# Rework of the first-block loading, the three RMS norms and layer norm's variance sum, the conv/pool order and the final eviction in a decoder-layer kernel

A Trainium2 kernel in Tile, reviewed for correctness before it was run.

## The reference

~~~python
import jax, jax.numpy as jnp
from jax import lax
import numpy as np
D_MODEL = 2048
BATCH = 1
SEQ = 256
DEPTH = 1
DEC_BATCH = 8
DEC_SEQ = 4
PAST_LEN = 2048
PAGE_SIZE = 128
D_MIX = D_MODEL
D_CONV = D_MIX // 2
N_CONV_HEADS = 4
D_POOL = D_MIX - D_CONV
N_POOL_GROUPS = 4
POOL_GROUP_W = D_POOL // N_POOL_GROUPS
POOL_WINDOWS = (2, 4, 8, 16)
POOL_MAX = 16
CONV_W = 31
D_FF = 4 * D_MODEL
D_IN = 2 * D_CONV + D_POOL
EPS = 1e-6
kernel_name = "hymba_style_conformer_conv_multiscale_pool_decoder_step"
def rmsnorm(x, g):
    xf = x.astype(jnp.float32)
    y = xf * lax.rsqrt(jnp.mean(xf * xf, axis=-1, keepdims=True) + EPS)
    return (y * g.astype(jnp.float32)).astype(x.dtype)
def layernorm(x, g, b):
    xf = x.astype(jnp.float32)
    mu = jnp.mean(xf, axis=-1, keepdims=True)
    var = jnp.mean(jnp.square(xf - mu), axis=-1, keepdims=True)
    y = (xf - mu) * lax.rsqrt(var + EPS)
    return (y * g.astype(jnp.float32) + b.astype(jnp.float32)).astype(x.dtype)
def depthwise_causal_conv(u_ext, w, b):
    c = u_ext.shape[-1]
    y = lax.conv_general_dilated(
        u_ext, w[:, None, :].astype(u_ext.dtype), window_strides=(1,), padding="VALID",
        dimension_numbers=("NWC", "WIO", "NWC"), feature_group_count=c)
    return y + b
def multiscale_pool(z_ext, pos0):
    bsz, L, _ = z_ext.shape
    H = POOL_MAX - 1
    T = L - H
    zf = z_ext.astype(jnp.float32).reshape(bsz, L, N_POOL_GROUPS, POOL_GROUP_W)
    cs = jnp.concatenate([jnp.zeros_like(zf[:, :1]), jnp.cumsum(zf, axis=1)], axis=1)
    win = jnp.array(POOL_WINDOWS, dtype=jnp.int32)
    hi = H + 1 + jnp.arange(T, dtype=jnp.int32)
    lo = hi[:, None] - win[None, :]
    g_idx = jnp.arange(N_POOL_GROUPS)[None, :]
    s = cs[:, hi] - cs[:, lo, g_idx]
    pos = pos0 + jnp.arange(T, dtype=jnp.int32)
    cnt = jnp.minimum(win[None, :], pos[:, None] + 1).astype(jnp.float32)
    d = s / cnt[None, :, :, None] - zf[:, H:]
    return d.astype(z_ext.dtype)
def trunk_layer(x, hist_conv, hist_pool, pos0, norm1_g, w_in, b_in, conv_w, conv_b,
                ln_g, ln_b, pool_w, pool_scale, w_out, norm2_g, w_ff1, w_ff2):
    bsz, T, _ = x.shape
    h = rmsnorm(x, norm1_g)
    proj = jnp.einsum("btd,de->bte", h, w_in) + b_in
    a, gate, z = proj[..., :D_CONV], proj[..., D_CONV:2 * D_CONV], proj[..., 2 * D_CONV:]
    u = a * jax.nn.sigmoid(gate)
    u_ext = jnp.concatenate([hist_conv.astype(u.dtype), u], axis=1)
    c = jax.nn.silu(layernorm(depthwise_causal_conv(u_ext, conv_w, conv_b), ln_g, ln_b))
    z_ext = jnp.concatenate([hist_pool.astype(z.dtype), z], axis=1)
    d = multiscale_pool(z_ext, pos0)
    p = jnp.einsum("btgc,gce->btge", d, pool_w).reshape(bsz, T, D_POOL) * pool_scale
    mix = jnp.concatenate([c, p], axis=-1)
    x = x + jnp.einsum("btm,md->btd", mix, w_out)
    h2 = rmsnorm(x, norm2_g)
    f = jnp.square(jax.nn.relu(jnp.einsum("btd,df->btf", h2, w_ff1)))
    x = x + jnp.einsum("btf,fd->btd", f, w_ff2)
    return x, u_ext[:, -(CONV_W - 1):], z_ext[:, -(POOL_MAX - 1):]
def setup_inputs(seed: int = 0) -> dict:
    key = jax.random.key(seed)
    ks = jax.random.split(key, 20)
    n = jax.random.normal
    f32 = jnp.float32
    return {
        "x_prompt": n(ks[0], (BATCH, SEQ, D_MODEL), f32),
        "x_sample": n(ks[1], (DEC_BATCH, DEC_SEQ, D_MODEL), f32),
        "state_conv": 0.5 * n(ks[2], (DEPTH, DEC_BATCH, CONV_W - 1, D_CONV), f32),
        "state_pool": n(ks[3], (DEPTH, DEC_BATCH, POOL_MAX - 1, D_POOL), f32),
        "norm1_g": 1.0 + 0.02 * n(ks[4], (DEPTH, D_MODEL), f32),
        "w_in": n(ks[5], (DEPTH, D_MODEL, D_IN), f32) * D_MODEL ** -0.5,
        "b_in": 0.02 * n(ks[6], (DEPTH, D_IN), f32),
        "conv_w": n(ks[7], (DEPTH, CONV_W, D_CONV), f32) * CONV_W ** -0.5,
        "conv_b": 0.02 * n(ks[8], (DEPTH, D_CONV), f32),
        "ln_g": 1.0 + 0.02 * n(ks[9], (DEPTH, D_CONV), f32),
        "ln_b": 0.02 * n(ks[10], (DEPTH, D_CONV), f32),
        "pool_w": n(ks[11], (DEPTH, N_POOL_GROUPS, POOL_GROUP_W, POOL_GROUP_W), f32) * POOL_GROUP_W ** -0.5,
        "pool_scale": 1.0 + 0.1 * n(ks[12], (DEPTH, D_POOL), f32),
        "w_out": n(ks[13], (DEPTH, D_MIX, D_MODEL), f32) * D_MIX ** -0.5,
        "norm2_g": 1.0 + 0.02 * n(ks[14], (DEPTH, D_MODEL), f32),
        "w_ff1": n(ks[15], (DEPTH, D_MODEL, D_FF), f32) * D_MODEL ** -0.5,
        "w_ff2": n(ks[16], (DEPTH, D_FF, D_MODEL), f32) * D_FF ** -0.5,
        "norm_f": 1.0 + 0.02 * n(ks[17], (D_MODEL,), f32),
    }
def reference(x_prompt, x_sample, state_conv, state_pool, norm1_g, w_in, b_in, conv_w, conv_b,
              ln_g, ln_b, pool_w, pool_scale, w_out, norm2_g, w_ff1, w_ff2, norm_f):
    xp, xs = x_prompt, x_sample
    conv_p, pool_p, conv_s, pool_s = [], [], [], []
    zc = jnp.zeros((BATCH, CONV_W - 1, D_CONV), x_prompt.dtype)
    zp = jnp.zeros((BATCH, POOL_MAX - 1, D_POOL), x_prompt.dtype)
    for l in range(DEPTH):
        params = (norm1_g[l], w_in[l], b_in[l], conv_w[l], conv_b[l], ln_g[l], ln_b[l],
                  pool_w[l], pool_scale[l], w_out[l], norm2_g[l], w_ff1[l], w_ff2[l])
        xp, cp, pp = trunk_layer(xp, zc, zp, 0, *params)
        xs, cs_, ps_ = trunk_layer(xs, state_conv[l], state_pool[l], PAST_LEN, *params)
        conv_p.append(cp); pool_p.append(pp); conv_s.append(cs_); pool_s.append(ps_)
    y_prompt = rmsnorm(xp, norm_f)
    y_sample = rmsnorm(xs, norm_f)
    new_conv_prompt = jnp.stack(conv_p, axis=0)
    new_pool_prompt = jnp.stack(pool_p, axis=0)
    new_conv_sample = jnp.stack(conv_s, axis=0)
    new_pool_sample = jnp.stack(pool_s, axis=0)
    return (y_prompt, y_sample, new_conv_prompt, new_pool_prompt, new_conv_sample, new_pool_sample)
_drawn_inputs = setup_inputs
def setup_inputs(seed=0):
    import zlib
    import numpy as np
    out = dict(_drawn_inputs(seed))
    spreads = {}
    factors = {'conv_b': 3.792, 'ln_g': 6.448, 'ln_b': 7.948, 'norm2_g': 3.435, 'norm_f': 2.812}
    for name, (base, spread) in spreads.items():
        noise = np.random.default_rng([zlib.crc32(name.encode()), seed]).standard_normal(out[name].shape)
        drawn = base * np.exp(spread * noise) if base else spread * noise
        out[name] = __import__('jax').numpy.asarray(drawn.astype(out[name].dtype))
    for name, factor in factors.items():
        out[name] = (out[name] * factor).astype(out[name].dtype)
    return out
~~~

## The kernel before

This version passed the check below.

~~~python
import itertools
from contextlib import ExitStack, contextmanager
import concourse.bass as bass
import concourse.tile as tile
from concourse import mybir
from concourse._compat import with_exitstack
from concourse.masks import make_identity
F32 = mybir.dt.float32
F32R = mybir.dt.float32r
AF = mybir.ActivationFunctionType
ALU = mybir.AluOpType
AX = mybir.AxisListType
PSUM = bass.MemoryType.PSUM
P = 128
D = 2048
SEQ = 256
NB, NS = 8, 4
T = SEQ + NB * NS
TB = T // 3
DC = DP = 1024
DFF = 8192
CW = 31
CH = CW - 1
PH = 15
EPS = 1e-6
KT = D // P
N8 = DC // P
WINDOWS = (2, 4, 8, 16)
FCH = 2048
US = CH + NS
UO = CH + SEQ
UL = UO + NB * US
ZS = PH + NS
ZO = PH + SEQ
ZL = ZO + NB * ZS
LATER = 1000000
CONVS, POOLS = (2, 3, 4, 5, 6, 7), (3, 2, 1, 0)
GROUPS = (3, 2, 1, 0)
def weight_blocks():
    def w_in(*cols):
        return [("w_in", r, cols) for r in range(0, D, 1024)]
    a, b = [w_in(i * P, DC + i * P) for i in range(2)]
    yield from (a[0], b[0], a[1], b[1])
    for i in CONVS:
        yield from w_in(i * P, DC + i * P)
    for g in POOLS:
        yield from w_in(2 * DC + 2 * g * P, 2 * DC + (2 * g + 1) * P)
    yield "pool_w", 0, (0, P)
    for r in (DC, 0):
        for c in range(0, D, 256):
            yield "w_out", r, (c, c + P)
    for ch in range(0, DFF, FCH):
        for c in range(ch, ch + FCH, 256):
            for r in range(0, D, 1024):
                yield "w_ff1", r, (c, c + P)
        for c in range(0, D, 256):
            for r in range(ch, ch + FCH, 1024):
                yield "w_ff2", r, (c, c + P)
VEC = (("norm1_g", 16), ("b_in", 24), ("conv_b", 8), ("ln_g", 8), ("ln_b", 8), ("pool_scale", 8), ("norm2_g", 16), ("norm_f", 16))
OFF, NV = {}, 0
for _k, _n in VEC:
    OFF[_k] = NV
    NV += _n
CWO = NV
NV += N8 * CW
@with_exitstack
def trunk_kernel(ctx: ExitStack, tc: tile.TileContext, io):
    nc = tc.nc
    const = ctx.enter_context(tc.tile_pool(name="const", bufs=1))
    rowp = ctx.enter_context(tc.tile_pool(name="rowp", bufs=4))
    wraw = ctx.enter_context(tc.tile_pool(name="wraw", bufs=6))
    wspl = ctx.enter_context(tc.tile_pool(name="wspl", bufs=4))
    actp = ctx.enter_context(tc.tile_pool(name="actp", bufs=40))
    tmpp = ctx.enter_context(tc.tile_pool(name="tmpp", bufs=6))
    prdp = ctx.enter_context(tc.tile_pool(name="prdp", bufs=1))
    acc = ctx.enter_context(tc.tile_pool(name="acc", bufs=4, space=PSUM))
    cvp = ctx.enter_context(tc.tile_pool(name="cvp", bufs=2, space=PSUM))
    msp = ctx.enter_context(tc.tile_pool(name="msp", bufs=2, space=PSUM))
    seen = {}
    def nm(s):
        seen[s] = seen.get(s, 0) + 1
        return f"{s}{seen[s]}"
    @contextmanager
    def later(by=LATER):
        tc.cur_priority += by
        yield
        tc.cur_priority -= by
    def row(name):
        return rowp.tile([P, T], F32, name=nm(name), tag="row")
    def act(name, **kw):
        return actp.tile([P, T], F32R, name=nm(name), **(kw or {"tag": "act"}))
    def tmp(name, n=T, tag="tmp", bufs=6):
        return tmpp.tile([P, n], F32, name=nm(name), tag=tag, bufs=bufs)
    def ms(name, n=512):
        return msp.tile([P, n], F32, name=nm(name), tag="ms", padded_shape=[P, 512])
    def bank(name, pool=acc, tag="ac"):
        return pool.tile([P, 512], F32, name=nm(name), tag=tag)
    def bank2():
        return [bank("ac") for _ in range(2)]
    def f32(t):
        return t[:].bitcast(F32)
    def samples(ap, n):
        return ap.rearrange("p (b t) -> p b t", t=n)
    def windows(ap, *dims):
        return bass.AP(ap.tensor, ap.offset, [ap.ap[0], *dims])
    vec = const.tile([P, NV], F32, name="vec")
    xT = const.tile([P, KT, T], F32, name="xT")
    uz = const.tile([P, N8 * (UL + ZL)], F32, name="uz")
    u_all = uz[:, 0 : N8 * UL].rearrange("p (k t) -> p k t", t=UL)
    z_all = uz[:, N8 * UL :].rearrange("p (k t) -> p k t", t=ZL)
    squares = uz[:, 0 : KT * T].rearrange("p (k t) -> p k t", t=T)
    def v(key, j):
        return vec[:, OFF[key] + j : OFF[key] + j + 1]
    next_block = itertools.count(4)
    def raw_tile():
        return wraw.tile([P, 4, 256], F32, name=nm("wr"), tag="wr")
    def load():
        src = io["w"][next(next_block)]
        raws = []
        for h in range(2):
            raw = raw_tile()
            nc.sync.dma_start(raw, src[:, 4 * h : 4 * h + 4, :])
            raws.append(raw)
        return raws
    def load_first(c, cuts=((0, 2),)):
        raw = raw_tile()
        to = raw[:].rearrange("p (b k) n -> p b k n", b=2)
        src = io["w"][2 * (c // 4) : 2 * (c // 4) + 2].rearrange("b p k n -> p b k n")
        for k0, k1 in cuts:
            nc.sync.dma_start(xT[:, 2 * c + k0 : 2 * c + k1, :], io["xT"][:, 2 * c + k0 : 2 * c + k1, :])
            at = 2 * (c % 4)
            nc.sync.dma_start(to[:, :, k0:k1, :], src[:, :, at + k0 : at + k1, :])
        return raw
    nc.scalar.dma_start(vec[:, 0:CWO], io["vec"][:, 0:CWO])
    first_raw = [load_first(0, ((0, 1), (1, 2)))]
    for c in range(1, 6):
        first_raw.append(load_first(c))
    nc.sync.dma_start(vec[:, CWO:NV], io["vec"][:, CWO:NV])
    for c in range(6, 8):
        first_raw.append(load_first(c))
    ones = const.tile([P, P], F32, name="ones")
    nc.vector.memset(ones, 1.0)
    avg = const.tile([P, P], F32, name="avg")
    nc.vector.memset(avg, 1.0 / DC)
    few = const.tile([P, 1], F32, name="few")
    def load_table(func, src):
        nc.scalar.activation(few[: src.shape[0], :], src, func)
    load_table(AF.Sqrt, ones[:, 0:1])
    warm = ms("warm")
    for j in range(12):
        nc.tensor.matmul(warm[:, 0:P], ones, ones, start=True, stop=True)
    ident = const.tile([TB, TB], F32, name="ident")
    make_identity(nc, ident)
    rise = const.tile([P, 4, PH], F32, name="rise")
    for g, w in enumerate(WINDOWS):
        for t in range(w - 1):
            nc.gpsimd.memset(rise[:, g, t : t + 1], w / (t + 1))
    def token_sums(parts, pt):
        for j in range(3):
            for n, t in enumerate(parts):
                nc.tensor.matmul(pt[:TB, j : j + 1], t[:, j * TB : (j + 1) * TB], ones[:, 0:1], start=n == 0, stop=n == len(parts) - 1)
    def rsqrt_rows(parts, scale, after=None):
        pt = ms("pt", 3)
        token_sums(parts, pt)
        st = const.tile([TB, 4, 3], F32, name=nm("st"))
        s = [st[:, n, :] for n in range(4)]
        nc.vector.tensor_scalar(s[0], pt[:TB, 0:3], scale, EPS, op0=ALU.mult, op1=ALU.add)
        nc.scalar.activation(s[1], s[0], AF.Sqrt)
        if after is not None:
            load_table(after, s[1][:, 0:1])
        nc.vector.reciprocal(s[2], s[1])
        nc.vector.tensor_tensor(s[3], s[2], s[2], op=ALU.mult)
        nc.vector.scalar_tensor_tensor(out=s[3], in0=s[3], scalar=-0.5, in1=s[0], op0=ALU.mult, op1=ALU.mult)
        nc.vector.scalar_tensor_tensor(out=s[2], in0=s[3], scalar=1.5, in1=s[2], op0=ALU.add, op1=ALU.mult)
        dg = tmp("dg")
        nc.vector.tensor_tensor(
            dg[:TB, :].rearrange("p (j t) -> p j t", t=TB),
            ident[:, None, :].to_broadcast([TB, 3, TB]),
            s[2][:, :, None].to_broadcast([TB, 3, TB]),
            op=ALU.mult,
        )
        pr = ms("pr")
        nc.tensor.matmul(pr[:, :T], ones[:TB, :], dg[:TB, :], start=True, stop=True)
        return pr
    def split(raw, eng, cuts=((0, 4),)):
        hi = wspl.tile([P, 4, 256], F32R, name=nm("whi"), tag="whi")
        lo = wspl.tile([P, 4, 256], F32R, name=nm("wlo"), tag="wlo")
        for a, b in cuts:
            nc.scalar.copy(hi[:, a:b, :], raw[:, a:b, :])
            eng.tensor_tensor(lo[:, a:b, :], raw[:, a:b, :], hi[:, a:b, :].bitcast(F32), op=ALU.subtract)
        return hi, lo
    def product(bank, rhs, w, first, last):
        (xh, xl), (wh, wl), b = rhs, w, bank[:, :T]
        nc.tensor.matmul(b, wh, xh, start=first, stop=False)
        nc.tensor.matmul(b, wh, xl, start=False, stop=False)
        nc.tensor.matmul(b, wl, xh, start=False, stop=last)
    def gemm(banks, rhs, m_outer=False):
        n = len(rhs)
        get = ready.pop()
        order = [(k, m) for k in range(n) for m in range(len(banks))]
        if m_outer:
            order.sort(key=lambda km: km[1])
        for k, m in order:
            product(banks[m], rhs[k], get(k, m), k == 0, k == n - 1)
        ready.extend(itertools.islice(weights, 1))
    korder = [2 * g + m for g in GROUPS for m in range(2)]
    def halves(parts, at=lambda k: k):
        def get(k, m):
            k = at(k)
            return tuple(t[:, k % 4, m * P : (m + 1) * P] for t in parts[k // 4])
        return get
    def weight_groups():
        V, G = nc.vector, nc.gpsimd
        for _ in range(len(CONVS) + len(POOLS)):
            yield halves([split(raw, G) for _ in range(2) for raw in load()])
        parts = [split(raw, G) for raw in load()]
        for g in GROUPS:
            yield halves(parts, lambda k, g=g: 2 * g + k)
        for _ in range(8):
            yield halves([split(raw, G) for raw in load()], lambda k: korder[k])
        for _ in range(8):
            yield halves([split(raw, V) for raw in load()])
        for _ in range(2 * DFF // 256):
            yield halves([split(raw, V) for _ in range(2) for raw in load()])
    weights = weight_groups()
    ready = []
    hx = []
    first_banks = bank2() + [bank("cv", cvp, "cv") for _ in range(2)]
    for c in range(8):
        pair = []
        for k in range(2 * c, 2 * c + 2):
            hh, hl = act("hh"), act("hl")
            nc.scalar.activation(hh, xT[:, k, :], AF.Copy, scale=v("norm1_g", k))
            nc.vector.scalar_tensor_tensor(out=hl, in0=xT[:, k, :], scalar=v("norm1_g", k), in1=f32(hh), op0=ALU.mult, op1=ALU.subtract)
            pair.append((hh, hl))
        raw = first_raw[c]
        if c == 0:
            hi = wspl.tile([P, 4, 256], F32R, name=nm("whi"), tag="whi")
            lo = wspl.tile([P, 4, 256], F32R, name=nm("wlo"), tag="wlo")
            views = [t[:].rearrange("p (b k) n -> p b k n", b=2) for t in (raw, hi, lo)]
            for k in range(2):
                r, h, l = [t[:, :, k, :] for t in views]
                nc.scalar.copy(h, r)
                nc.vector.tensor_tensor(l, r, h.bitcast(F32), op=ALU.subtract)
        else:
            hi, lo = split(raw, nc.vector if c < 5 else nc.gpsimd)
        nc.scalar.activation(squares[:, 2 * c : 2 * c + 2, :], xT[:, 2 * c : 2 * c + 2, :], AF.Square)
        def lhs(t, k, m):
            return t[:, 2 * (m // 2) + k, (m % 2) * P : (m % 2 + 1) * P]
        for k0, k1 in ((0, 1), (1, 2)) if c == 0 else ((0, 2),):
            for w, x in ((hi, 0), (hi, 1), (lo, 0)):
                for k in range(k0, k1):
                    for m in range(4):
                        nc.tensor.matmul(
                            first_banks[m][:, :T], lhs(w, k, m), pair[k][x],
                            start=c == 0 and k == 0 and w is hi and x == 0, stop=c == 7 and k == 1 and w is lo,
                        )
        hx += pair
        if c == 3:
            tot = [row("tot")]
            nc.vector.tensor_reduce(tot[0], squares[:, 0:8, :].rearrange("p k t -> p t k"), axis=AX.X, op=ALU.add)
        if c == 7:
            tot.append(row("tot"))
            nc.vector.tensor_reduce(tot[1], squares[:, 8:16, :].rearrange("p k t -> p t k"), axis=AX.X, op=ALU.add)
    ready.extend(itertools.islice(weights, 1))
    rb = row("rb")
    nc.scalar.copy(rb, rsqrt_rows(tot, 1.0 / D, AF.Sigmoid)[:, :T])
    nc.gpsimd.memset(u_all[:, :, 0:CH], 0.0)
    nc.gpsimd.memset(z_all[:, :, 0:PH], 0.0)
    nc.sync.dma_start(u_all[:, :, UO:UL], io["hist_c"])
    cs = {}
    sum_c = row("sum_c")
    def conv_gates(i, bk):
        up = u_all[:, i, 0:UO]
        us = samples(u_all[:, i, UO:UL], US)
        a, g = bk[0][:, :T], bk[1][:, :T]
        tg = tmp("tg")
        nc.vector.tensor_tensor(g, g, rb, op=ALU.mult)
        nc.vector.tensor_tensor(a, a, rb, op=ALU.mult)
        nc.scalar.activation(tg, g, AF.Sigmoid, bias=v("b_in", 8 + i))
        if i == N8 - 1:
            load_table(AF.Sqrt, tg[:, 0:1])
        for out, a, b in ((up[:, CH:UO], a[:, :SEQ], tg[:, :SEQ]), (us[:, :, CH:US], samples(a[:, SEQ:T], NS), samples(tg[:, SEQ:T], NS))):
            nc.vector.scalar_tensor_tensor(out=out, in0=a, scalar=v("b_in", i), in1=b, op0=ALU.add, op1=ALU.mult)
    def conv_taps(pair):
        with later():
            pc, cw = {}, {}
            for i in pair:
                cs[i] = actp.tile([P, T], F32, name=nm("c"), tag="c", bufs=8)
                pc[i] = cvp.tile([P, SEQ], F32, name=nm("pc"), tag="cv", padded_shape=[P, 512])
                cw[i] = vec[:, CWO + i * CW : CWO + (i + 1) * CW]
                nc.scalar.activation(pc[i], u_all[:, i, 0:SEQ], AF.Identity, bias=v("conv_b", i), scale=cw[i][:, 0:1])
            for i in pair:
                prd = prdp.tile([P, NB, NS, CW], F32, name=nm("prd"), tag="prd")
                src = windows(u_all[:, i, UO:UL], (US, NB), (1, NS), (1, CW))
                nc.gpsimd.tensor_tensor(prd, src, cw[i][:, None, None, :].to_broadcast([P, NB, NS, CW]), op=ALU.mult)
                cso = cs[i][:, SEQ:T]
                nc.vector.tensor_reduce(samples(cso, NS), prd, axis=AX.X, op=ALU.add)
                nc.scalar.activation(cso, cso, AF.Identity, bias=v("conv_b", i))
            for w in range(1, CW):
                for i in pair:
                    dst = pc[i] if w < CW - 1 else cs[i][:, 0:SEQ]
                    nc.vector.scalar_tensor_tensor(out=dst, in0=u_all[:, i, w : w + SEQ], scalar=cw[i][:, w : w + 1], in1=pc[i], op0=ALU.mult, op1=ALU.add)
            for i in pair:
                if i == 0:
                    nc.gpsimd.tensor_copy(sum_c, cs[i])
                else:
                    nc.gpsimd.tensor_tensor(sum_c, sum_c, cs[i], op=ALU.add)
    conv_gates(1, first_banks[2:4])
    conv_gates(0, first_banks[0:2])
    conv_taps((0, 1))
    for i in CONVS:
        bk = bank2()
        gemm(bk, hx)
        if i == 3:
            nc.sync.dma_start(z_all[:, :, ZO:ZL], io["hist_p"])
        conv_gates(i, bk)
        if i % 2:
            conv_taps((i - 1, i))
    dd = {}
    def pool_group(g):
        bk = bank2()
        gemm(bk, hx)
        w = WINDOWS[g]
        for m in range(2):
            i = 2 * g + m
            z = z_all[:, i, :]
            zs = samples(z[:, ZO:ZL], ZS)
            b = bk[m][:, :T]
            nc.vector.tensor_tensor(b, b, rb, op=ALU.mult)
            nc.scalar.activation(z[:, PH:ZO], b[:, 0:SEQ], AF.Identity, bias=v("b_in", 16 + i))
            nc.scalar.activation(zs[:, :, PH:ZS], samples(b[:, SEQ:T], NS), AF.Identity, bias=v("b_in", 16 + i))
            s, step, n = z, 1, w
            if w > 8:
                s, step, n = tmp("s", ZL, "s", 2), 4, w // 4
                nc.vector.tensor_reduce(s[:, 3:ZL], windows(z[:, 0 : ZL - 3], (1, ZL - 3), (1, 4)), axis=AX.X, op=ALU.add)
            at = PH - step * (n - 1)
            nc.vector.tensor_reduce(b[:, 0:SEQ], windows(s[:, at:], (1, SEQ), (step, n)), axis=AX.X, op=ALU.add)
            nc.vector.tensor_reduce(samples(b[:, SEQ:T], NS), windows(s[:, ZO + at :], (ZS, NB), (1, NS), (step, n)), axis=AX.X, op=ALU.add)
            nc.vector.tensor_tensor(b[:, 0 : w - 1], b[:, 0 : w - 1], rise[:, g, 0 : w - 1], op=ALU.mult)
            nc.vector.scalar_tensor_tensor(out=b[:, 0:SEQ], in0=b[:, 0:SEQ], scalar=1.0 / w, in1=z[:, PH:ZO], op0=ALU.mult, op1=ALU.subtract)
            bs = samples(b[:, SEQ:T], NS)
            nc.vector.scalar_tensor_tensor(out=bs, in0=bs, scalar=1.0 / w, in1=zs[:, :, PH:], op0=ALU.mult, op1=ALU.subtract)
            dh, dl = act("dh", tag="p", bufs=16), act("dl", tag="p", bufs=16)
            nc.scalar.copy(dh, b)
            nc.vector.tensor_tensor(dl, b, f32(dh), op=ALU.subtract)
            dd[i] = (dh, dl)
    for g in POOLS:
        pool_group(g)
    with later(2 * LATER):
        nc.sync.dma_start(io["u_out"], u_all[:, :, UO - CH : UL])
        nc.sync.dma_start(io["z_out"], z_all[:, :, ZO - PH : ZL])
    mixp = {}
    for g in GROUPS:
        bk = bank2()
        gemm(bk, [dd[2 * g], dd[2 * g + 1]])
        for m in range(2):
            i = 2 * g + m
            mh, ml = act("ph"), act("pl")
            nc.scalar.activation(mh, bk[m][:, :T], AF.Copy, scale=v("pool_scale", i))
            nc.vector.scalar_tensor_tensor(out=ml, in0=bk[m][:, :T], scalar=v("pool_scale", i), in1=f32(mh), op0=ALU.mult, op1=ALU.subtract)
            mixp[i] = (mh, ml)
    mixc = []
    def norm_begin():
        pmean = ms("pmean")
        nc.tensor.matmul(pmean[:, :T], avg, sum_c, start=True, stop=True)
        ssc = row("ssc")
        for i in range(N8):
            nc.vector.tensor_tensor(cs[i], cs[i], pmean[:, :T], op=ALU.subtract)
            if i == 0:
                nc.scalar.activation(ssc, cs[i], AF.Square)
            else:
                q = bank("q", cvp, "cv")[:, :T]
                nc.scalar.activation(q, cs[i], AF.Square)
                nc.vector.tensor_tensor(ssc, ssc, q, op=ALU.add)
        return ssc
    def norm_end(ssc):
        rl = rsqrt_rows([ssc], 1.0 / DC, AF.Silu)
        for i in range(N8):
            n = tmp("n")
            nc.vector.tensor_tensor(n, cs[i], rl[:, :T], op=ALU.mult)
            mh, ml = act("mh"), act("ml")
            cc = tmp("cc")
            nc.scalar.activation(cc, n, AF.Silu, bias=v("ln_b", i), scale=v("ln_g", i))
            nc.scalar.copy(mh, cc)
            nc.vector.tensor_tensor(ml, cc, f32(mh), op=ALU.subtract)
            mixc.append((mh, ml))
    for g in range(8):
        bk = bank2()
        gemm(bk, [mixp[k] for k in korder])
        for m in range(2):
            nc.vector.tensor_tensor(xT[:, 2 * g + m, :], xT[:, 2 * g + m, :], bk[m][:, :T], op=ALU.add)
        if g == 2:
            ssc = norm_begin()
        if g == 4:
            norm_end(ssc)
    x1 = []
    ss2 = row("ss2")
    for g in range(8):
        bk = bank2()
        gemm(bk, mixc)
        for m in range(2):
            k = 2 * g + m
            xk = xT[:, k, :]
            nc.vector.tensor_tensor(xk, xk, bk[m][:, :T], op=ALU.add)
            kw = {"tag": "p", "bufs": 16} if k < 8 else {"tag": "c", "bufs": 8} if k >= 12 else {}
            ah, al = act("ah", **kw), act("al", **kw)
            nc.scalar.activation(ah, xk, AF.Copy, scale=v("norm2_g", k))
            nc.vector.scalar_tensor_tensor(out=al, in0=xk, scalar=v("norm2_g", k), in1=f32(ah), op0=ALU.mult, op1=ALU.subtract)
            x1.append((ah, al))
            if k == 0:
                nc.scalar.activation(ss2, xk, AF.Square)
            else:
                q2 = bank("q", cvp, "cv")[:, :T]
                nc.scalar.activation(q2, xk, AF.Square)
                nc.vector.tensor_tensor(ss2, ss2, q2, op=ALU.add)
    r2 = row("r2")
    ssf = row("ssf")
    for ch in range(DFF // FCH):
        fx = []
        for g in range(FCH // 256):
            bk = bank2()
            gemm(bk, x1)
            if ch == 0 and g == 0:
                nc.scalar.copy(r2, rsqrt_rows([ss2], 1.0 / D)[:, :T])
            for m in range(2):
                t = tmp("t")
                nc.vector.scalar_tensor_tensor(out=t, in0=bk[m][:, :T], scalar=0.0, in1=r2, op0=ALU.max, op1=ALU.mult)
                f = tmp("f")
                nc.scalar.activation(f, t, AF.Square)
                fh, fl = act("fh"), act("fl")
                nc.scalar.copy(fh, f)
                nc.vector.tensor_tensor(fl, f, f32(fh), op=ALU.subtract)
                fx.append((fh, fl))
        last = ch == DFF // FCH - 1
        for g in range(8):
            bk = bank2()
            gemm(bk, fx, m_outer=last and g == 7)
            for m in range(2):
                k = 2 * g + m
                xk = xT[:, k, :]
                nc.vector.tensor_tensor(xk, xk, bk[m][:, :T], op=ALU.add)
                if last:
                    if k == 0:
                        nc.scalar.activation(ssf, xk, AF.Square)
                    else:
                        qf = tmp("q")
                        nc.scalar.activation(qf, xk, AF.Square)
                        if k < KT - 1:
                            nc.vector.tensor_tensor(ssf, ssf, qf, op=ALU.add)
                    nc.scalar.activation(xk, xk, AF.Copy, scale=v("norm_f", k))
    rf = rsqrt_rows([ssf, qf], 1.0 / D)
    for k0, n in ((0, 1), (1, 2), (3, 4), (7, 4), (11, 3), (14, 2)):
        xk = xT[:, k0 : k0 + n, :]
        nc.vector.tensor_tensor(xk, xk, rf[:, None, :T].to_broadcast([P, n, T]), op=ALU.mult)
        nc.sync.dma_start(io["yT"][:, k0 : k0 + n, :], xk)
def kernel(**inputs):
    import numpy as np
    import concourse.bacc as _bacc
    import concourse.tile as _tile
    from concourse import mybir as _mybir
    from concourse.bass_utils import run_bass_kernel_spmd as _run
    a = {k: np.asarray(x) for k, x in inputs.items()}
    def cols(x):
        return x.reshape(-1, P).T
    def history(x, room):
        h = x.shape[1]
        x = np.pad(x, ((0, 0), (0, NS), (0, 0))).reshape(NB, room, N8, P)
        return x.transpose(3, 2, 0, 1).reshape(P, N8, NB * room)
    def block(name, row, cols):
        w = a[name].reshape(-1, a[name].shape[-1])[row : row + 1024]
        w = np.concatenate([w[:, c : c + P] for c in cols], axis=1)
        return w.reshape(8, P, 256).transpose(1, 0, 2)
    conv_w = a["conv_w"][0].reshape(CW, N8, P).transpose(2, 1, 0).reshape(P, N8 * CW)
    x = np.concatenate([a["x_prompt"].reshape(SEQ, D), a["x_sample"].reshape(NB * NS, D)])
    arrays = {
        "vec": np.concatenate([cols(a[k].reshape(-1)) for k, _ in VEC] + [conv_w], axis=1),
        "xT": x.T.reshape(KT, P, T).transpose(1, 0, 2),
        "hist_c": history(a["state_conv"][0], US),
        "hist_p": history(a["state_pool"][0], ZS),
        "w": np.stack([block(*b) for b in weight_blocks()]),
    }
    arrays = {f"in_{k}": np.ascontiguousarray(x) for k, x in arrays.items()}
    outs = {"yT": (P, KT, T), "u_out": (P, N8, UL - UO + CH), "z_out": (P, N8, ZL - ZO + PH)}
    nc = _bacc.Bacc("TRN2", target_bir_lowering=False, num_devices=1)
    io = {k[3:]: nc.dram_tensor(k, x.shape, _mybir.dt.from_np(x.dtype), kind="ExternalInput").ap() for k, x in arrays.items()}
    for k, shape in outs.items():
        io[k] = nc.dram_tensor(f"out_{k}", shape, F32, kind="ExternalOutput").ap()
    with _tile.TileContext(nc, schedule_with_timeline_sim=True) as tc:
        trunk_kernel(tc, io)
    r = _run(nc, [arrays], core_ids=[0]).results[0]
    y = r["out_yT"].transpose(1, 0, 2).reshape(D, T).T
    def state(x, h):
        x = x.transpose(2, 1, 0).reshape(-1, N8 * P)
        return x[None, None, :h], x[h:].reshape(1, NB, h + NS, N8 * P)[:, :, NS:]
    cp, cs = state(r["out_u_out"], CH)
    pp, ps = state(r["out_z_out"], PH)
    return tuple(np.ascontiguousarray(o) for o in (y[:SEQ].reshape(1, SEQ, D), y[SEQ:].reshape(NB, NS, D), cp, pp, cs, ps))
~~~

## The change

The version shortens the serial stretches around the norms. Each sum of squares is reduced and broadcast by one matmul against `ones` (two into one bank for the final norm), and the reciprocal root with one Newton step is then taken on the whole `[P, T]` row, so no diagonal matrix or second broadcast matmul is needed. The weight load of chunk 1 is cut finer and the input loads are reordered so that the first products start sooner. The pool groups move ahead of the last conv group, and the final norm's sum is threaded into the last product through hooks.

~~~diff
--- before.py
+++ after.py
@@ -3,9 +3,8 @@
 import concourse.bass as bass
 import concourse.tile as tile
 from concourse import mybir
 from concourse._compat import with_exitstack
-from concourse.masks import make_identity
 F32 = mybir.dt.float32
 F32R = mybir.dt.float32r
 AF = mybir.ActivationFunctionType
 ALU = mybir.AluOpType
@@ -15,9 +14,8 @@
 D = 2048
 SEQ = 256
 NB, NS = 8, 4
 T = SEQ + NB * NS
-TB = T // 3
 DC = DP = 1024
 DFF = 8192
 CW = 31
 CH = CW - 1
@@ -33,19 +31,17 @@
 ZS = PH + NS
 ZO = PH + SEQ
 ZL = ZO + NB * ZS
 LATER = 1000000
-CONVS, POOLS = (2, 3, 4, 5, 6, 7), (3, 2, 1, 0)
 GROUPS = (3, 2, 1, 0)
+SEQUENCE = [("conv", i) for i in range(2, 7)] + [("pool", g) for g in GROUPS] + [("conv", 7)]
 def weight_blocks():
     def w_in(*cols):
         return [("w_in", r, cols) for r in range(0, D, 1024)]
     a, b = [w_in(i * P, DC + i * P) for i in range(2)]
     yield from (a[0], b[0], a[1], b[1])
-    for i in CONVS:
-        yield from w_in(i * P, DC + i * P)
-    for g in POOLS:
-        yield from w_in(2 * DC + 2 * g * P, 2 * DC + (2 * g + 1) * P)
+    for kind, i in SEQUENCE:
+        yield from w_in(i * P, DC + i * P) if kind == "conv" else w_in(2 * DC + 2 * i * P, 2 * DC + (2 * i + 1) * P)
     yield "pool_w", 0, (0, P)
     for r in (DC, 0):
         for c in range(0, D, 256):
             yield "w_out", r, (c, c + P)
@@ -107,9 +103,9 @@
     xT = const.tile([P, KT, T], F32, name="xT")
     uz = const.tile([P, N8 * (UL + ZL)], F32, name="uz")
     u_all = uz[:, 0 : N8 * UL].rearrange("p (k t) -> p k t", t=UL)
     z_all = uz[:, N8 * UL :].rearrange("p (k t) -> p k t", t=ZL)
-    squares = uz[:, 0 : KT * T].rearrange("p (k t) -> p k t", t=T)
+    squares = uz[:, N8 * UL : N8 * UL + 8 * T].rearrange("p (n k t) -> p n k t", k=2, t=T)
     def v(key, j):
         return vec[:, OFF[key] + j : OFF[key] + j + 1]
     next_block = itertools.count(4)
     def raw_tile():
@@ -121,68 +117,64 @@
             raw = raw_tile()
             nc.sync.dma_start(raw, src[:, 4 * h : 4 * h + 4, :])
             raws.append(raw)
         return raws
-    def load_first(c, cuts=((0, 2),)):
-        raw = raw_tile()
-        to = raw[:].rearrange("p (b k) n -> p b k n", b=2)
+    first_raw = [raw_tile() for _ in range(8)]
+    def load_x(k, n, eng=nc.sync):
+        eng.dma_start(xT[:, k : k + n, :], io["xT"][:, k : k + n, :])
+    def load_first(c, k0=0, k1=2):
+        to = first_raw[c][:].rearrange("p (b k) n -> p b k n", b=2)
         src = io["w"][2 * (c // 4) : 2 * (c // 4) + 2].rearrange("b p k n -> p b k n")
-        for k0, k1 in cuts:
-            nc.sync.dma_start(xT[:, 2 * c + k0 : 2 * c + k1, :], io["xT"][:, 2 * c + k0 : 2 * c + k1, :])
-            at = 2 * (c % 4)
-            nc.sync.dma_start(to[:, :, k0:k1, :], src[:, :, at + k0 : at + k1, :])
-        return raw
+        at = 2 * (c % 4)
+        nc.sync.dma_start(to[:, :, k0:k1, :], src[:, :, at + k0 : at + k1, :])
     nc.scalar.dma_start(vec[:, 0:CWO], io["vec"][:, 0:CWO])
-    first_raw = [load_first(0, ((0, 1), (1, 2)))]
-    for c in range(1, 6):
-        first_raw.append(load_first(c))
+    load_first(0, 0, 1)
+    load_x(0, 1, nc.scalar)
+    load_x(1, 1)
+    load_first(0, 1, 2)
+    load_x(2, 2)
+    load_first(1, 0, 1)
+    load_first(1, 1, 2)
+    load_x(4, 4)
+    load_first(2)
+    load_x(8, 4)
+    load_first(3)
+    load_x(12, 4)
     nc.sync.dma_start(vec[:, CWO:NV], io["vec"][:, CWO:NV])
-    for c in range(6, 8):
-        first_raw.append(load_first(c))
+    for c in range(4, 8):
+        load_first(c)
+    nc.sync.dma_start(u_all[:, :, UO:UL], io["hist_c"])
     ones = const.tile([P, P], F32, name="ones")
     nc.vector.memset(ones, 1.0)
     avg = const.tile([P, P], F32, name="avg")
     nc.vector.memset(avg, 1.0 / DC)
     few = const.tile([P, 1], F32, name="few")
+    eps = const.tile([P, 1], F32, name="eps")
+    nc.vector.memset(eps, EPS)
     def load_table(func, src):
         nc.scalar.activation(few[: src.shape[0], :], src, func)
     load_table(AF.Sqrt, ones[:, 0:1])
     warm = ms("warm")
-    for j in range(12):
+    for j in range(8):
         nc.tensor.matmul(warm[:, 0:P], ones, ones, start=True, stop=True)
-    ident = const.tile([TB, TB], F32, name="ident")
-    make_identity(nc, ident)
     rise = const.tile([P, 4, PH], F32, name="rise")
     for g, w in enumerate(WINDOWS):
         for t in range(w - 1):
             nc.gpsimd.memset(rise[:, g, t : t + 1], w / (t + 1))
-    def token_sums(parts, pt):
-        for j in range(3):
-            for n, t in enumerate(parts):
-                nc.tensor.matmul(pt[:TB, j : j + 1], t[:, j * TB : (j + 1) * TB], ones[:, 0:1], start=n == 0, stop=n == len(parts) - 1)
-    def rsqrt_rows(parts, scale, after=None):
-        pt = ms("pt", 3)
-        token_sums(parts, pt)
-        st = const.tile([TB, 4, 3], F32, name=nm("st"))
-        s = [st[:, n, :] for n in range(4)]
-        nc.vector.tensor_scalar(s[0], pt[:TB, 0:3], scale, EPS, op0=ALU.mult, op1=ALU.add)
-        nc.scalar.activation(s[1], s[0], AF.Sqrt)
+    nc.gpsimd.memset(u_all[:, :, 0:CH], 0.0)
+    def token_sum(bank, t, first=True, last=True):
+        nc.tensor.matmul(bank[:, :T], ones, t, start=first, stop=last)
+    def rsqrt_rows(bank, out, scale, after=None):
+        s1, s2 = tmp("s"), tmp("s")
+        b = bank[:, :T]
+        nc.scalar.activation(s1, b, AF.Sqrt, bias=eps[:, 0:1], scale=scale)
         if after is not None:
-            load_table(after, s[1][:, 0:1])
-        nc.vector.reciprocal(s[2], s[1])
-        nc.vector.tensor_tensor(s[3], s[2], s[2], op=ALU.mult)
-        nc.vector.scalar_tensor_tensor(out=s[3], in0=s[3], scalar=-0.5, in1=s[0], op0=ALU.mult, op1=ALU.mult)
-        nc.vector.scalar_tensor_tensor(out=s[2], in0=s[3], scalar=1.5, in1=s[2], op0=ALU.add, op1=ALU.mult)
-        dg = tmp("dg")
-        nc.vector.tensor_tensor(
-            dg[:TB, :].rearrange("p (j t) -> p j t", t=TB),
-            ident[:, None, :].to_broadcast([TB, 3, TB]),
-            s[2][:, :, None].to_broadcast([TB, 3, TB]),
-            op=ALU.mult,
-        )
-        pr = ms("pr")
-        nc.tensor.matmul(pr[:, :T], ones[:TB, :], dg[:TB, :], start=True, stop=True)
-        return pr
+            load_table(after, s1[:, 0:1])
+        nc.vector.tensor_scalar(b, b, scale / 2, EPS / 2, op0=ALU.mult, op1=ALU.add)
+        nc.vector.reciprocal(s2, s1)
+        nc.vector.tensor_tensor(b, b, s2, op=ALU.mult)
+        nc.vector.scalar_tensor_tensor(out=s2, in0=s1, scalar=0.5, in1=b, op0=ALU.mult, op1=ALU.add)
+        nc.vector.reciprocal(out, s2)
     def split(raw, eng, cuts=((0, 4),)):
         hi = wspl.tile([P, 4, 256], F32R, name=nm("whi"), tag="whi")
         lo = wspl.tile([P, 4, 256], F32R, name=nm("wlo"), tag="wlo")
         for a, b in cuts:
@@ -193,15 +185,16 @@
         (xh, xl), (wh, wl), b = rhs, w, bank[:, :T]
         nc.tensor.matmul(b, wh, xh, start=first, stop=False)
         nc.tensor.matmul(b, wh, xl, start=False, stop=False)
         nc.tensor.matmul(b, wl, xh, start=False, stop=last)
-    def gemm(banks, rhs, m_outer=False):
+    def gemm(banks, rhs, m_outer=False, hooks={}):
         n = len(rhs)
         get = ready.pop()
         order = [(k, m) for k in range(n) for m in range(len(banks))]
         if m_outer:
             order.sort(key=lambda km: km[1])
-        for k, m in order:
+        for j, (k, m) in enumerate(order):
+            hooks.get(j, bool)()
             product(banks[m], rhs[k], get(k, m), k == 0, k == n - 1)
         ready.extend(itertools.islice(weights, 1))
     korder = [2 * g + m for g in GROUPS for m in range(2)]
     def halves(parts, at=lambda k: k):
@@ -210,9 +203,9 @@
             return tuple(t[:, k % 4, m * P : (m + 1) * P] for t in parts[k // 4])
         return get
     def weight_groups():
         V, G = nc.vector, nc.gpsimd
-        for _ in range(len(CONVS) + len(POOLS)):
+        for _ in range(len(SEQUENCE)):
             yield halves([split(raw, G) for _ in range(2) for raw in load()])
         parts = [split(raw, G) for raw in load()]
         for g in GROUPS:
             yield halves(parts, lambda k, g=g: 2 * g + k)
@@ -225,50 +218,58 @@
     weights = weight_groups()
     ready = []
     hx = []
     first_banks = bank2() + [bank("cv", cvp, "cv") for _ in range(2)]
+    total = ms("total")
+    def square(c):
+        to = squares[:, 0] if c == 0 else squares[:, 1 + c % 3]
+        nc.scalar.activation(to, xT[:, 2 * c : 2 * c + 2, :], AF.Square)
+        if c:
+            nc.vector.tensor_tensor(squares[:, 0], squares[:, 0], to, op=ALU.add)
+    def lhs(t, k, m):
+        return t[:, 2 * (m // 2) + k, (m % 2) * P : (m % 2 + 1) * P]
     for c in range(8):
         pair = []
-        for k in range(2 * c, 2 * c + 2):
-            hh, hl = act("hh"), act("hl")
-            nc.scalar.activation(hh, xT[:, k, :], AF.Copy, scale=v("norm1_g", k))
-            nc.vector.scalar_tensor_tensor(out=hl, in0=xT[:, k, :], scalar=v("norm1_g", k), in1=f32(hh), op0=ALU.mult, op1=ALU.subtract)
-            pair.append((hh, hl))
-        raw = first_raw[c]
-        if c == 0:
-            hi = wspl.tile([P, 4, 256], F32R, name=nm("whi"), tag="whi")
-            lo = wspl.tile([P, 4, 256], F32R, name=nm("wlo"), tag="wlo")
-            views = [t[:].rearrange("p (b k) n -> p b k n", b=2) for t in (raw, hi, lo)]
-            for k in range(2):
-                r, h, l = [t[:, :, k, :] for t in views]
-                nc.scalar.copy(h, r)
-                nc.vector.tensor_tensor(l, r, h.bitcast(F32), op=ALU.subtract)
-        else:
-            hi, lo = split(raw, nc.vector if c < 5 else nc.gpsimd)
-        nc.scalar.activation(squares[:, 2 * c : 2 * c + 2, :], xT[:, 2 * c : 2 * c + 2, :], AF.Square)
-        def lhs(t, k, m):
-            return t[:, 2 * (m // 2) + k, (m % 2) * P : (m % 2 + 1) * P]
-        for k0, k1 in ((0, 1), (1, 2)) if c == 0 else ((0, 2),):
+        hi = wspl.tile([P, 4, 256], F32R, name=nm("whi"), tag="whi")
+        lo = wspl.tile([P, 4, 256], F32R, name=nm("wlo"), tag="wlo")
+        views = [t[:].rearrange("p (b k) n -> p b k n", b=2) for t in (first_raw[c], hi, lo)]
+        steps = ((0, 1), (1, 2)) if c < 2 else ((0, 2),)
+        for k0, k1 in steps:
+            for k in range(2 * c + k0, 2 * c + k1):
+                hh, hl = act("hh"), act("hl")
+                if k == 0:
+                    nc.vector.tensor_scalar(hh, xT[:, k, :], v("norm1_g", k), None, op0=ALU.mult)
+                else:
+                    nc.scalar.activation(hh, xT[:, k, :], AF.Copy, scale=v("norm1_g", k))
+                nc.vector.scalar_tensor_tensor(out=hl, in0=xT[:, k, :], scalar=v("norm1_g", k), in1=f32(hh), op0=ALU.mult, op1=ALU.subtract)
+                pair.append((hh, hl))
+            if len(steps) == 2:
+                r, h, l = [t[:, :, k0, :] for t in views]
+            else:
+                r, h, l = first_raw[c], hi, lo
+            nc.scalar.copy(h, r)
+            nc.vector.tensor_tensor(l, r, h.bitcast(F32) if len(steps) == 2 else f32(hi), op=ALU.subtract)
             for w, x in ((hi, 0), (hi, 1), (lo, 0)):
+                if c == 7 and w is lo:
+                    token_sum(total, rows[0])
                 for k in range(k0, k1):
                     for m in range(4):
                         nc.tensor.matmul(
                             first_banks[m][:, :T], lhs(w, k, m), pair[k][x],
                             start=c == 0 and k == 0 and w is hi and x == 0, stop=c == 7 and k == 1 and w is lo,
                         )
+                if c == 7 and w is hi and x == 0:
+                    square(6)
+                    square(7)
+                    rows = [row("tot")]
+                    nc.vector.tensor_tensor(rows[0], squares[:, 0, 0], squares[:, 0, 1], op=ALU.add)
         hx += pair
-        if c == 3:
-            tot = [row("tot")]
-            nc.vector.tensor_reduce(tot[0], squares[:, 0:8, :].rearrange("p k t -> p t k"), axis=AX.X, op=ALU.add)
-        if c == 7:
-            tot.append(row("tot"))
-            nc.vector.tensor_reduce(tot[1], squares[:, 8:16, :].rearrange("p k t -> p t k"), axis=AX.X, op=ALU.add)
+        if 0 < c < 7:
+            square(c - 1)
     ready.extend(itertools.islice(weights, 1))
     rb = row("rb")
-    nc.scalar.copy(rb, rsqrt_rows(tot, 1.0 / D, AF.Sigmoid)[:, :T])
-    nc.gpsimd.memset(u_all[:, :, 0:CH], 0.0)
+    rsqrt_rows(total, rb, 1.0 / D, AF.Sigmoid)
     nc.gpsimd.memset(z_all[:, :, 0:PH], 0.0)
-    nc.sync.dma_start(u_all[:, :, UO:UL], io["hist_c"])
     cs = {}
     sum_c = row("sum_c")
     def conv_gates(i, bk):
         up = u_all[:, i, 0:UO]
@@ -305,19 +306,8 @@
                 if i == 0:
                     nc.gpsimd.tensor_copy(sum_c, cs[i])
                 else:
                     nc.gpsimd.tensor_tensor(sum_c, sum_c, cs[i], op=ALU.add)
-    conv_gates(1, first_banks[2:4])
-    conv_gates(0, first_banks[0:2])
-    conv_taps((0, 1))
-    for i in CONVS:
-        bk = bank2()
-        gemm(bk, hx)
-        if i == 3:
-            nc.sync.dma_start(z_all[:, :, ZO:ZL], io["hist_p"])
-        conv_gates(i, bk)
-        if i % 2:
-            conv_taps((i - 1, i))
     dd = {}
     def pool_group(g):
         bk = bank2()
         gemm(bk, hx)
@@ -325,12 +315,13 @@
         for m in range(2):
             i = 2 * g + m
             z = z_all[:, i, :]
             zs = samples(z[:, ZO:ZL], ZS)
-            b = bk[m][:, :T]
-            nc.vector.tensor_tensor(b, b, rb, op=ALU.mult)
-            nc.scalar.activation(z[:, PH:ZO], b[:, 0:SEQ], AF.Identity, bias=v("b_in", 16 + i))
-            nc.scalar.activation(zs[:, :, PH:ZS], samples(b[:, SEQ:T], NS), AF.Identity, bias=v("b_in", 16 + i))
+            p = bk[m][:, :T]
+            nc.vector.tensor_tensor(p, p, rb, op=ALU.mult)
+            nc.scalar.activation(z[:, PH:ZO], p[:, 0:SEQ], AF.Identity, bias=v("b_in", 16 + i))
+            nc.scalar.activation(zs[:, :, PH:ZS], samples(p[:, SEQ:T], NS), AF.Identity, bias=v("b_in", 16 + i))
+            b = ms("d")[:, :T]
             s, step, n = z, 1, w
             if w > 8:
                 s, step, n = tmp("s", ZL, "s", 2), 4, w // 4
                 nc.vector.tensor_reduce(s[:, 3:ZL], windows(z[:, 0 : ZL - 3], (1, ZL - 3), (1, 4)), axis=AX.X, op=ALU.add)
@@ -344,10 +335,21 @@
             dh, dl = act("dh", tag="p", bufs=16), act("dl", tag="p", bufs=16)
             nc.scalar.copy(dh, b)
             nc.vector.tensor_tensor(dl, b, f32(dh), op=ALU.subtract)
             dd[i] = (dh, dl)
-    for g in POOLS:
-        pool_group(g)
+    def conv_group(i):
+        bk = bank2()
+        gemm(bk, hx)
+        conv_gates(i, bk)
+    conv_gates(1, first_banks[2:4])
+    conv_gates(0, first_banks[0:2])
+    conv_taps((0, 1))
+    for kind, i in SEQUENCE:
+        (conv_group if kind == "conv" else pool_group)(i)
+        if kind == "conv" and (i % 2 or i == 6):
+            conv_taps((i,) if i >= 6 else (i - 1, i))
+        if i == 3 and kind == "conv":
+            nc.sync.dma_start(z_all[:, :, ZO:ZL], io["hist_p"])
     with later(2 * LATER):
         nc.sync.dma_start(io["u_out"], u_all[:, :, UO - CH : UL])
         nc.sync.dma_start(io["z_out"], z_all[:, :, ZO - PH : ZL])
     mixp = {}
@@ -374,9 +376,11 @@
                 nc.scalar.activation(q, cs[i], AF.Square)
                 nc.vector.tensor_tensor(ssc, ssc, q, op=ALU.add)
         return ssc
     def norm_end(ssc):
-        rl = rsqrt_rows([ssc], 1.0 / DC, AF.Silu)
+        rl = ms("rl")
+        token_sum(rl, ssc)
+        rsqrt_rows(rl, rl[:, :T], 1.0 / DC, AF.Silu)
         for i in range(N8):
             n = tmp("n")
             nc.vector.tensor_tensor(n, cs[i], rl[:, :T], op=ALU.mult)
             mh, ml = act("mh"), act("ml")
@@ -414,16 +418,18 @@
                 q2 = bank("q", cvp, "cv")[:, :T]
                 nc.scalar.activation(q2, xk, AF.Square)
                 nc.vector.tensor_tensor(ss2, ss2, q2, op=ALU.add)
     r2 = row("r2")
+    pss = ms("pss")
     ssf = row("ssf")
+    pf = ms("pf")
     for ch in range(DFF // FCH):
         fx = []
         for g in range(FCH // 256):
             bk = bank2()
-            gemm(bk, x1)
+            gemm(bk, x1, hooks={4: lambda: token_sum(pss, ss2)} if ch == 0 and g == 0 else {})
             if ch == 0 and g == 0:
-                nc.scalar.copy(r2, rsqrt_rows([ss2], 1.0 / D)[:, :T])
+                rsqrt_rows(pss, r2, 1.0 / D)
             for m in range(2):
                 t = tmp("t")
                 nc.vector.scalar_tensor_tensor(out=t, in0=bk[m][:, :T], scalar=0.0, in1=r2, op0=ALU.max, op1=ALU.mult)
                 f = tmp("f")
@@ -434,10 +440,9 @@
                 fx.append((fh, fl))
         last = ch == DFF // FCH - 1
         for g in range(8):
             bk = bank2()
-            gemm(bk, fx, m_outer=last and g == 7)
-            for m in range(2):
+            def evict(m):
                 k = 2 * g + m
                 xk = xT[:, k, :]
                 nc.vector.tensor_tensor(xk, xk, bk[m][:, :T], op=ALU.add)
                 if last:
@@ -447,13 +452,22 @@
                         qf = tmp("q")
                         nc.scalar.activation(qf, xk, AF.Square)
                         if k < KT - 1:
                             nc.vector.tensor_tensor(ssf, ssf, qf, op=ALU.add)
+                        else:
+                            token_sum(pf, qf, first=False)
                     nc.scalar.activation(xk, xk, AF.Copy, scale=v("norm_f", k))
-    rf = rsqrt_rows([ssf, qf], 1.0 / D)
+            if last and g == 7:
+                gemm(bk, fx, m_outer=True, hooks={16: lambda: evict(0), 28: lambda: token_sum(pf, ssf, last=False)})
+            else:
+                gemm(bk, fx)
+                evict(0)
+            evict(1)
+    rf = row("rf")
+    rsqrt_rows(pf, rf, 1.0 / D)
     for k0, n in ((0, 1), (1, 2), (3, 4), (7, 4), (11, 3), (14, 2)):
         xk = xT[:, k0 : k0 + n, :]
-        nc.vector.tensor_tensor(xk, xk, rf[:, None, :T].to_broadcast([P, n, T]), op=ALU.mult)
+        nc.vector.tensor_tensor(xk, xk, rf[:, None, :].to_broadcast([P, n, T]), op=ALU.mult)
         nc.sync.dma_start(io["yT"][:, k0 : k0 + n, :], xk)
 def kernel(**inputs):
     import numpy as np
     import concourse.bacc as _bacc
~~~

## The check

The check is the build for the chip, then a run in the instruction-level simulator with its race detector on. The run must end, and the outputs must be finite and agree with the reference within bounds. The ways it can end:

A. it passes
B. a data race: two accesses to the same memory (SBUF, PSUM or DRAM) that nothing orders, a PSUM bank conflict among them
C. a semaphore race: a wait that different increments can meet, or an increment or clear that is not ordered with a wait and can change what the wait sees
D. deadlock or hang: instructions wait on each other for ever, whether the build finds the cycle, the simulator stops, or the run times out
E. NaN or inf turns up in an output or on the way
F. wrong values: finite, but they differ from the reference by more than the check allows
G. a read of memory that was never written or still holds another tile's data, or an access out of bounds
H. the build refuses the kernel: no space, an operand or instruction that the hardware rules do not allow, or a check of the builder such as low-precision accumulation
I. the chip stops the program with an error

## The review, before the run

**Weight order.** `SEQUENCE` drives both `weight_blocks()` and the trace loop. It has ten entries of two blocks each, matching `range(len(SEQUENCE))` and `count(4)`. Taps run as (0,1), (2,3), (4,5), (6,), (7,), so `sum_c` gets each channel block once.

**First raw tiles.** Eight tiles are made for six `wr` slots, but a slot is taken at first write, and `load_first` writes them in order 0 to 7. Tiles 6 and 7 wait for the splits of tiles 0 and 1. Those splits need only loads already issued, so no cycle arises. The `load_x` calls cover 0, 1, 2–3, 4–7, 8–11 and 12–15, which is all sixteen.

**`squares` overlay.** It now occupies 8·288 = 2304 columns at the start of `z_all`, which has 8·423 = 3384. It no longer touches `u_all`, so the early `hist_c` load and the memset of `u_all[:, :, 0:CH]` are disjoint from it. The memset of `z_all` and the `hist_p` load come later in the trace on the same tile `uz`, so Tile orders them.

**Sum of squares.** `square(c - 1)` runs for c = 1 to 6, giving 0 to 5; trip 7 adds 6 and 7. Scratch index `1 + c % 3` never hits the accumulator at 0. `rows` is set after the (hi, 0) pass and read at the lo pass, once each.

**First products.** In the two-step trips `pair` holds one entry at step (0,1) and two at (1,2), and only the written half of `hi`/`lo` is read. `start` fires once per bank, at c = 0, k = 0.

**`rsqrt_rows`.** With x = scale·b + eps, s1 ≈ √x. The bank becomes x/2, then x/(2·s1). `s2` is 0.5·s1 + x/(2·s1), the Newton step for √x, and `out` is its reciprocal. Every DVE instruction has at most one PSUM input. ScalarE reads the bank before VectorE overwrites it, ordered by the tile's dependences. `rl` as both bank and output is safe, since the last step reads only `s2`.

**PSUM.** Pools still take 4 + 2 + 2 = 8 banks. `ms` order is warm, total, eight `d`, pmean, rl, pss, pf. In trace order never more than two are live. `d` is written over both 0:SEQ and SEQ:T before `dh` reads it.

**Final norm (least trusted).** The last product has 16·2 = 32 steps, m outer. Hook 16 runs `evict(0)`, when bank 0 is complete. It adds block 14 to `ssf`. Hook 28 starts `pf` with `ssf` (blocks 0–14), and `evict(1)` adds block 15 with `first=False`. No other matmul writes that bank, so its written bits hold. `evict` reads `g`, `bk` and `last` within the same trip, so late binding does no harm.

**Other slots.** Rows run tot, rb, sum_c, ssc, ss2, r2, ssf, rf on four slots; each reuse follows the old row's last reader. `hx` (32 `act` tiles) is now held through conv 7, but pool outputs go to tag `p`, and `mixp` is first written after conv 7's product. `tmp` needs one more tile at a time out of six. SBUF sums to about 198 KiB per partition, under the roughly 208 usable by the Trainium skill's SBUF page.

**Builder risks.** `tensor_scalar(hh, ..., None, op0=ALU.mult)` writes F32R from VectorE, as `hl` and `lo` already did. A `None` second scalar is new here, as is the two-index slice `squares[:, 0]`. Both look ordinary. No use of `TB`, `CONVS`, `POOLS` or `ident` remains.

**Numerics.** The sums are fp32 matmuls like the existing `pmean`, and the root is refined once as before. Nothing loses precision.

Chances: A 87%, B 1%, C 1%, D 3%, E 1%, F 3%, G 1%, H 3%, I 0%.

Forecast: A

## The result

The version passed the check. It also gave the right result on a Trainium2 chip.

## Why

The version passed the check and was right on the chip. No run with a part left out is shown, so the broken variants below are read from the code and are marked "not run".

**Final norm.** The last product has 16 entries in `fx` and two banks, with `m_outer=True`, so steps 0 to 15 all belong to bank 0 and steps 16 to 31 to bank 1. `hooks={16: lambda: evict(0), ...}` runs before the product of step 16, after bank 0's last write. `evict(0)` handles k = 14, adds its square to `ssf`, and only then does hook 28 trace `token_sum(pf, ssf, last=False)`. `evict(1)` handles k = 15 and adds `token_sum(pf, qf, first=False)` into the same bank. The matmuls between the two go to bank 1 of the product, so nothing clears `pf`'s written bits. A hook at 15 would have traced the eviction before the last K-block of bank 0, so block 14 would be a partial sum. Hook 28 placed ahead of hook 16 would have dropped block 14 from the norm (both not run).

**First products.** For c = 0 and 1 the work is cut by k. The load, the split and `lhs` all use index 2·b + k, so step (0, 1) reads only what it has written. `start=c == 0 and k == 0 and w is hi and x == 0` is true once in each of the four banks. Without `k == 0` the second step would start the banks again and lose the first row block (not run).

**The sum for the first norm.** `square(c - 1)` covers 0 to 5 in trips 1 to 6, and trip 7 adds 6 and 7. `rows[0]` is formed after the (hi, 0) pass and used before the (lo, 0) pass. TensorE waits there on VectorE, which waits on ScalarE. That chain needs `xT` and `squares`; the wspl slots that trip 7's split needs come free through matmuls earlier in TensorE's order. No cycle arises.

**The overlay.** `squares` takes 2304 of the 3384 columns of `z_all` and none of `u_all`. That frees the early `hist_c` load from it. The memset of `z_all[:, :, 0:PH]` and the `hist_p` load come after the last read of `squares` in code order, on the same tile `uz`, so Tile orders them. At its old size, 16·288 = 4608 columns from column 0, `squares` would have covered all of `u_all`'s 4464 columns, and `square` would have overwritten the history loaded early (not run).

**Slots.** Eight `first_raw` tiles share six slots. Tiles 6 and 7 are first written last, and wait for the splits of tiles 0 and 1, whose loads stand earlier on the same queue. The `ms` tag has two slots; the tiles come in the order warm, total, eight `d`, pmean, rl, pss, pf, and each one's last use precedes the write that needs its slot (`warm` is never read).

**Numerics.** `rsqrt_rows` computes s1 ≈ √x, then 0.5·s1 + (x/2)/s1, then the reciprocal. `scale / 2` and `EPS / 2` both carry the half. ScalarE reads the bank before `tensor_scalar` overwrites it, through the tile's dependences. Passing `rl` as both bank and `out` is safe, because the last instruction reads only `s2`.

**Not settled.** The margin inside the bounds is not shown, nor whether the Newton step is needed to meet them.

## On a chip

The Trainium skill's ScalarE page gives `sqrt` a loose generation budget of 65536 ULP (it also reports at most 58 ULP measured for inputs in [1,2)), and the Newton step in `rsqrt_rows` is the code's cover for it. The reported right result on a Trainium2 chip covers the inputs of that run; nothing shown speaks of other inputs.

## The review in hindsight

The forecast was right. The deciding step was the count at the place it trusted least: "The last product has 16·2 = 32 steps, m outer", which puts `evict(0)` after bank 0's last product and `ssf` into `pf` only once block 14 is in it. The placing of `squares` inside `z_all` and the slot order of the eight raw tiles were also worked out with numbers.

Two points were lighter. The review said `rows` is "read at the lo pass, once each" but did not follow the chain from TensorE back through VectorE and ScalarE to show that the wait in the middle of the products cannot close a cycle; the code shows that it cannot. "Both look ordinary", on the `None` scalar and the two-index slice, was a judgement that the passed check confirmed.

## What to carry to other kernels

When evictions or sums are threaded into a running product by step number, count the steps and check that each bank's last product stands before its eviction, and that a sum is read only after its last term. When scratch is overlaid on a buffer that is loaded earlier than before, compare the column ranges again. When a matmul in the middle of a stream waits on other engines, follow that chain back and check that nothing in it needs a later matmul.
